# A change to a kernel

A Trainium2 kernel in raw Bass. Each change is traced through the code before it is run; then its result is given, and at the end why.

## The inputs

From the reference program:

~~~python
D_MODEL = 1024
BATCH = 1
SEQ = 256
DEPTH = 1
CHUNK = 64
LEFT_CHUNKS = 8
BAND = LEFT_CHUNKS + 1
N_HEADS = 16
HEAD_DIM = 64
D_ATTN = N_HEADS * HEAD_DIM
MAX_REL = 128
D_RNN = D_MODEL
N_RG_BLOCKS = 16
RG_BLOCK = D_RNN // N_RG_BLOCKS
CONV_W = 4
RG_C = 8.0
D_FF = ((8 * D_MODEL // 3 + 255) // 256) * 256
IN_COLS = 3 * D_ATTN + 2 * D_RNN + 2 * D_MODEL
EPS = 1e-6
NEG_INF = -1e30
DEPTH_2 = 2
N_MIXERS = 2
DN_HEADS = 8
DN_HEAD_DIM = 128
DN_DIM = DN_HEADS * DN_HEAD_DIM
DN_CONV = 4
DN_CHUNK = 64
DN_IN = 4 * DN_DIM + 2 * DN_HEADS
MB_HEADS = 8
MB_HEAD_DIM = D_MODEL // MB_HEADS
MB_DIM = MB_HEADS * MB_HEAD_DIM
MB_BLOCK = 256
MB_TOPK = 3
MB_QCHUNK = 16
D_FF_2 = 4 * D_MODEL
RMS_EPS = 1e-6
N_DN_LAYERS = (DEPTH_2 + 1) // 2
N_MB_LAYERS = DEPTH_2 // 2
_drawn_inputs = setup_inputs
def setup_inputs(seed=0):
    out = dict(first_inputs(seed))
    for name, value in second_inputs(seed + 1).items():
        if name != "x":
            out[name + "_2"] = value
    return out
def setup_inputs(seed=0):
    import zlib
    import numpy as np
    out = dict(_drawn_inputs(seed))
    spreads = {}
    factors = {'b_merge': 32.961,
     'conv_b': 2.708,
     'b_rg_r': 59.542,
     'b_rg_i': 39.567,
     'mix_norm_g_2': 2.701,
     'dn_out_norm_g_2': 5.394,
     'final_norm_g_2': 7.711,
     'mlp_norm_g_2': 8.0}
    for name, (base, spread) in spreads.items():
        noise = np.random.default_rng([zlib.crc32(name.encode()), seed]).standard_normal(out[name].shape)
        drawn = base * np.exp(spread * noise) if base else spread * noise
        out[name] = __import__('jax').numpy.asarray(drawn.astype(out[name].dtype))
    for name, factor in factors.items():
        out[name] = (out[name] * factor).astype(out[name].dtype)
    return out
~~~

## The kernel

This version passes the check below. Parts that the changes do not touch are left out, as marked.

~~~python
from contextlib import ExitStack
import concourse.bass as bass
from concourse import mybir
F32 = mybir.dt.float32
F32R = mybir.dt.float32r
ALU = mybir.AluOpType
ACT = mybir.ActivationFunctionType
AX_X = mybir.AxisListType.X
P = 128
D = 1024
TOK = 256
KB = D // P
TT = TOK // P
SLOTS = 3
CW = 2048
NCOL = CW // KB
KROWS = CW // D
FF1 = 2816
FF2 = 4096
# ... lines 20 to 26 stand in the diff
]
TOTAL = sum(n for _, n in SEGMENTS)
VECTORS = [
    ("norm_mix_g", 8), ("b_merge", 16), ("conv_w", 32), ("conv_b", 8), ("b_rg_r", 8),
    ("b_rg_i", 8), ("rg_lambda", 8), ("norm_ffn_g", 8), ("final_norm_g", 8),
# ... lines 32 to 37 left out
        self.name, self.first, self.n = name, first, n
def plan():
    out, at = {}, 0
# ... lines 41 to 44 left out
class Step:
    def __init__(self, seg, j, i):
        self.seg, self.j, self.i = seg, j, i
        self.base = seg.first + j
        self.slot = self.base % SLOTS
    def _plus(self, n, per):
        return n if self.i is None else self.i * per + n
    @property
    def rel(self):
        return self._plus(self.j, SLOTS)
    def rel_at(self, off):
        return self._plus(self.j + off, SLOTS)
    def count(self, off=0):
        return self._plus(self.base + 1 + off, SLOTS)
    def local(self, off=0, per=1):
        return self._plus((self.j + 1) * per + off, SLOTS * per)
    def uses(self, ahead=0, per=1):
        return self._plus(((self.base + ahead) // SLOTS + 1) * per, per)
def steps(eng, seg, body, head=0, tail=0):
    for j in range(head):
        body(Step(seg, j, None))
    turns = (seg.n - head - tail) // SLOTS
    at = head
    if turns >= 2:
        with eng.Fori(0, turns, 1) as i:
            for j in range(SLOTS):
                body(Step(seg, head + j, i))
        at += turns * SLOTS
    for j in range(at, seg.n):
        body(Step(seg, j, None))
class Chain:
    def __init__(self, sem):
        self.sem, self.n = sem, 0
    def __call__(self, ins):
        self.n += 1
        ins.then_inc(self.sem, 1)
        return self.n
    def wait(self, eng, n=None):
        eng.wait_ge(self.sem, self.n if n is None else n)
def build(nc, a):
    seg = plan()
    K1 = 1024
    base = -(-nc.sbuf_base // 64) * 64
    def sb(name, shape, dt, kib):
        return nc.alloc_sbuf_tensor_at(name, shape, dt, offset=base + int(kib * K1) // 32 * 32)
    RC = sb("RC", [P, 4], F32, 111.3)
# ... lines 91 to 93 left out
    Z = 111.75
# ... lines 95 to 97 left out
    H = sb("H", [P, KB, TOK], F32, 72)
    XH = sb("XH", [P, KB, TOK], F32R, 80)
    XL = sb("XL", [P, KB, TOK], F32R, 88)
# ... lines 101 to 107 stand in the diff
    TAP = sb("TAP", [P, 1, TOK], F32, 107)
    RSTD = sb("RSTD", [P, TOK], F32, 108)
    WBA = sb("WBA", [P, KB, 16], F32, 109)
    EPSC = sb("EPSC", [P, 1], F32, 109.5)
    SP8 = sb("SP8", [P, 8], F32, 109.6)
    NSP8 = sb("NSP8", [P, 8], F32, 109.7)
# ... lines 114 to 118 left out
    SMALL = sb("SMALL", [P, 6, 16], F32, 110.3)
# ... lines 120 to 123 left out
    BEG = sb("BEG", [P, 8], F32, 111.1)
    LAST = sb("LAST", [P, 8], F32, 111.2)
# ... lines 126 to 145 stand in the diff
    HL = sb("HL", [P, 32, TOK], F32R, Z + 32)
    SG = sb("SG", [P, SLOTS, 512], F32, Z + 64)
# ... lines 148 to 175 left out
    ext_dram = nc.dram_tensor("bias_rows", [16, 384], F32, kind="Internal").ap()
    vec_at, at = {}, 0
    for name, n in VECTORS:
        vec_at[name] = at
        at += n
    def vec(name, j):
        return VEC[:, bass.ds(j + vec_at[name], 1)]
    with ExitStack() as ctx:
        PS = ctx.enter_context(nc.psum_tensor("PS", [P, 8, 512], F32))
# ... lines 185 to 188 left out
        hi_done = sem("hi_done")
        lo_done = sem("lo_done")
# ... lines 191 to 197 stand in the diff
          dve pool sg_done hp_done hh_done hl_done tap0 tap1 tap2 tap3 tapped silu_done ba_done beta_done
          ey_done g_ready gc_sum gc_done sm_ready l2sq l2sum l2sd rnc unit_rows l2done b_done b_read dt_ready
# ... lines 200 to 203 left out
        s_ = type("Sems", (), s)
        block = ctx.enter_context(nc.Block())
        def cols(w, c0, n=NCOL):
            return w.rearrange("(k p) n -> p k n", p=P)[:, :, bass.ds(c0, n)]
# ... lines 208 to 215 stand in the diff
            if name == "mv":
                return cols(a["mb_w_in"], rel * NCOL + 2048)
            if name == "mq":
                return cols(a["mb_w_in"], (rel % 2) * D + (rel // 2) * NCOL)
            if name in ("u0", "u1"):
                return cols(a["mlp_w_up"][int(name[1])], rel * NCOL)
# ... lines 222 to 227 left out
        def fetch(eng, st):
            if st.i is not None or st.base >= SLOTS:
                eng.wait_ge(lo_done, st.count(-SLOTS))
            name = st.seg.name
            k = KROWS if name in ("fo", "w0", "w1") else KB
            dst = RAW[:, st.slot, :].rearrange("p (k n) -> p k n", k=k)
            eng.dma_start(dst, source(name, st.rel)).then_inc(raw_in[st.slot], 16)
# ... lines 235 to 238 left out
        def split_hi(act, st, ahead="next"):
            n = ahead_of(st) if ahead == "next" else ahead
            if n is None:
                return
            k = slot_of(st, n)
            act.wait_ge(raw_in[k], st.uses(n, 16))
            if st.i is not None or st.base + n >= SLOTS:
                act.wait_ge(mm_done, st.count(n - SLOTS))
            act.activation(WH[:, k], RAW[:, k], ACT.Copy).then_inc(hi_done, 1)
        def split_lo(dve, st, ahead="next"):
            n = ahead_of(st) if ahead == "next" else ahead
            if n is None:
                return
            k = slot_of(st, n)
            dve.wait_ge(hi_done, st.count(n))
            dve.tensor_tensor(WL[:, k], RAW[:, k], WH[:, k].bitcast(F32), ALU.subtract).then_inc(lo_done, 1)
# ... lines 255 to 261 left out
        def multiply(pe, st, xh, xl, pieces=None, tokens_out=False, between=None):
            pe.wait_ge(lo_done, st.count())
            bank_free(pe, st)
            h = WH[:, st.slot].rearrange("p (k n) -> p k n", k=KB)
            l = WL[:, st.slot].rearrange("p (k n) -> p k n", k=KB)
            for b in range(2):
                if b and between:
                    between()
                out = PS[:, st.slot, b * TOK:(b + 1) * TOK]
                part = slice(b * P, b * P + P)
                for k in range(KB):
                    if pieces is not None and b == 0 and k % 2 == 0:
                        pe.wait_ge(pieces[0], pieces[1] + k // 2 + 1)
                    if tokens_out:
                        mm = product_t(pe, out, xh[:, k, part], xl[:, k, part], h[:, k], l[:, k], k == 0, k == KB - 1)
                    else:
                        mm = product(pe, out, h[:, k, part], l[:, k, part], xh[:, k], xl[:, k], k == 0, k == KB - 1)
            mm.then_inc(mm_done, 1)
# ... lines 280 to 283 left out
        def multiply_rows(pe, st, ready):
# ... lines 285 to 288 left out
            first = st.i is None and st.j == 0
# ... lines 290 to 308 left out
        FINAL = 6
# ... lines 310 to 331 left out
        def norm_high(act, m, p, squares=squares):
            wait_h(act, m, p)
            if m != FINAL:
                for j in (2 * p, 2 * p + 1):
                    ins = act.activation(XH[:, j], H[:, j], ACT.Copy, scale=weight(m, j))
# ... lines 337 to 339 left out
        def norm_low(dve, m, p):
            dve.wait_ge(s_.xh_ready, 4 * m + p + 1)
            for j in (2 * p, 2 * p + 1):
                ins = dve.scalar_tensor_tensor(out=XL[:, j], in0=H[:, j], scalar=weight(m, j), in1=XH[:, j].bitcast(F32),
# ... lines 344 to 371 left out
        def norm_root(act, m):
            act.wait_ge(s_.sum_done, m + 1)
            if m == 2:
                act.activation(SDC[:, 0:2], PS[:, 4, 0:4].rearrange("p (c x) -> p c x", x=2)[:, :, 0], ACT.Sqrt,
                               bias=EPSC[:], scale=1.0 / D).then_inc(s_.sd_done, 1)
                act.wait_ge(s_.second_in, 1)
                act.activation(SDC[:, 2:4], SDC[:, 2:4], ACT.Sqrt, bias=EPSC[:], scale=1.0 / D).then_inc(s_.sd_done, 1)
            elif m == FINAL:
                act.activation(RH[:], PS[:, 4, 0:TOK], ACT.Sqrt, bias=EPSC[:], scale=1.0 / D).then_inc(s_.sd_done, 1)
            else:
                act.activation(SDC[:, 0:2], PS[:, 4, 0:2], ACT.Sqrt, bias=EPSC[:], scale=1.0 / D).then_inc(s_.sd_done, 1)
# ... lines 383 to 392 left out
        def norm_scale(dve, ch, m):
# ... lines 394 to 416 left out
        def by_rows(n):
            return RSTD[:, None, :].to_broadcast([P, n, TOK])
        def scale_rows(dve, sg, m):
            for b in range(4):
                if b < 3:
                    dve.wait_ge(s_.rows_done, 3 * h4_no[sg.name] - 2 + b)
                else:
                    dve.wait_ge(mm_done, sg.first + sg.n)
# ... lines 425 to 431 left out
        def add_rows(pool, sg):
            for b in range(4):
                pool.wait_ge(s_.rows_scaled, 4 * h4_no[sg.name] - 3 + b)
                hb = H[:, 2 * b:2 * b + 2, :]
                ins = pool.tensor_tensor(hb, hb, XN[:, 2 * b:2 * b + 2, :], ALU.add)
                if b < SLOTS:
                    ins.then_inc(freed[b], sum(1 for c in range(sg.first, sg.first + sg.n) if c % SLOTS == b))
                else:
                    ins.then_inc(s_.h4, 1)
        SCALE = {False: 64.0 ** -0.5, True: 128.0 ** -0.5}
        OUTB = (7, 3, 4, 7)
        def heads(n):
            for e in range(2):
                if n < 8:
                    rows_, j = slice(64 * e, 64 * e + 64), n
                    yield 2 * n + e, QK[rows_, j], QK[rows_, 8 + j], slice((2 * n + e) * 64, (2 * n + e) * 64 + 64), PS[rows_, 7, 0:TOK]
                else:
                    h = 2 * (n - 8) + e
                    yield h, QK[:, h], QK[:, 8 + h], slice(h * P, h * P + P), PS[:, OUTB[n - 8], e * TOK:(e + 1) * TOK]
        def attn_scores(pe, n):
            for e, (_, q, k, _, _) in enumerate(heads(n)):
                pe.matmul(PS[:, 3 + e, 0:P], q[:, 0:P], k[:, 0:P], start=True, stop=True)
                mm = pe.matmul(PS[:, 3 + e, P:384], q[:, P:TOK], k[:, 0:TOK], start=True, stop=True)
            mm.then_inc(s_.scored, 1)
        def attn_shift(dve, ch, n):
# ... lines 457 to 468 left out
            for e in range(2):
                for t, w in ((0, P), (1, TOK)):
                    ch.wait(dve, ch.n - 3)
                    ch(dve.tensor_reduce(out=NMX[:, 2 * e + t:2 * e + t + 1], in_=PR[:, e, P * t:P * t + w],
                                         axis=AX_X, op=ALU.max))
            ch.wait(dve)
            dve.tensor_scalar(NMX[:], NMX[:], -SCALE[True] if moba else -1.0, None, ALU.mult).then_inc(s_.shifted, 1)
        def attn_exp(act, n):
            act.wait_ge(s_.shifted, n + 1)
            for e in range(2):
                for t, w in ((0, P), (1, TOK)):
                    i = 2 * e + t
                    pr = PR[:, e, P * t:P * t + w]
                    act.activation(pr, pr, ACT.Exp, bias=NMX[:, i:i + 1], scale=SCALE[True] if n >= 8 else 1.0,
                                   accum_out=SUM[:, i:i + 1]).then_inc(s_.exped, 1)
        def attn_scale(dve, ch, n):
            dve.wait_ge(s_.exped, 4 * n + 4)
            ch(dve.reciprocal(RSUM[:], SUM[:]))
            ch.wait(dve)
            for e in range(2):
                for t, w in ((0, P), (1, TOK)):
                    pr = PR[:, e, P * t:P * t + w]
                    dve.tensor_scalar(pr, pr, RSUM[:, 2 * e + t:2 * e + t + 1], None, ALU.mult).then_inc(s_.scaled, 1)
        def attn_turn(pe, n):
            pe.wait_ge(s_.scaled, 4 * n + 4)
            if n:
                pe.wait_ge(s_.pt_ready, 2 * n)
            for e in range(2):
                for b in range(3):
                    mm = pe.transpose(PS[:, 5 + e, P * b:P * b + P], PR[:, e, P * b:P * b + P], IDENT[:])
            mm.then_inc(s_.turned, 1)
        def turned_to(n):
            return PT if n < 8 else PTM[:, n - 8]
        def attn_pt(act, n):
            act.wait_ge(s_.turned, n + 1)
            for e in range(2):
                act.activation(turned_to(n)[:, e], PS[:, 5 + e, 0:384], ACT.Copy).then_inc(s_.pt_ready, 1)
        def attn_pv(pe, n):
            pe.wait_ge(s_.pt_ready, 2 * n + 2)
            if n in (9, 10):
                pe.wait_ge(s_.shifted, 12)
            elif n:
                pe.wait_ge(s_.ol_done, 9 if n == 11 else n)
            for e, (_, _, _, vc, out) in enumerate(heads(n)):
                pt = turned_to(n)
                pe.matmul(out[:, 0:P], VT[:, 0, vc], pt[:, e, 0:P], start=True, stop=True, skip_group_check=True)
                pe.matmul(out[:, P:TOK], VT[:, 0, vc], pt[:, e, P:TOK], start=True, stop=False, skip_group_check=True)
                mm = pe.matmul(out[:, P:TOK], VT[:, 1, vc], pt[:, e, TOK:384], start=False, stop=True, skip_group_check=True)
            mm.then_inc(s_.pv_done, 1)
        def out_blocks(n):
            if n < 8:
                return slice(n, n + 1), PS[:, 7, 0:TOK].rearrange("p (c t) -> p c t", c=1)
            return slice(2 * (n - 8), 2 * (n - 8) + 2), PS[:, OUTB[n - 8], :].rearrange("p (c t) -> p c t", c=2)
        def attn_oh(act, n):
            act.wait_ge(s_.pv_done, n + 1)
            b, ps = out_blocks(n)
            act.activation(OH[:, b], ps, ACT.Copy).then_inc(s_.oh_done, 1)
        def attn_ol(dve, n):
            dve.wait_ge(s_.oh_done, n + 1)
            b, ps = out_blocks(n)
            dve.tensor_tensor(OL[:, b], ps, OH[:, b].bitcast(F32), ALU.subtract).then_inc(s_.ol_done, 1)
# ... lines 530 to 532 left out
        def moba_step(t):
            return Step(seg["mq"], t, None) if t < 8 else Step(seg["mv"], t - 8, None)
        def two(ap):
            return ap.rearrange("p (c t) -> p c t", c=2)
        def bank(st):
            return two(PS[:, st.slot, :])
        @block.sync
        def _(sp):
# ... lines 541 to 547 stand in the diff
            sp.wait_ge(s_.out_done, 64)
        @block.gpsimd
        def _(pool):
            pc = Chain(s_.pool)
            pc(pool.memset(ONES[:], 1.0))
            pool.memset(EPSC[:], EPS).then_inc(s_.const, 1)
# ... lines 554 to 565 stand in the diff
            pool.wait_ge(s_.row_in, 48)
            fg, g3 = vec_at["final_norm_g"], vec_at["mix_norm_g_2"]
            pc(pool.memset(W2[:, :, 0:1], 1.0))
            pc(pool.tensor_tensor(W2[:, :, 1], VEC[:, fg:fg + KB], VEC[:, fg:fg + KB], ALU.mult))
            pc(pool.tensor_tensor(G23[:], VEC[:, fg:fg + KB], VEC[:, g3:g3 + KB], ALU.mult))
            pc.wait(pool)
            pool.tensor_tensor(WBA[:], WBA[:], G23[:, :, None].to_broadcast([P, KB, 16]), ALU.mult).then_inc(s_.prep, 1)
            norm_add(pool, pc, 0)
            iot = nc.alloc_sbuf_tensor_at("IOT", [P, TOK], mybir.dt.int32, offset=base + int((Z + 89) * K1))
            pc(pool.iota(iot[:], pattern=[[1, TOK]], base=-P, channel_multiplier=-1))
            pc.wait(pool)
            pc(pool.tensor_copy(NALI[:], iot[:]))
# ... lines 578 to 589 stand in the diff
                    pc.wait(pool)
                    pc(pool.tensor_scalar(TAP[:, 0], XR[:, j, t:t + TOK], vec("conv_w", 8 * t + j), 1.0, ALU.mult, ALU.mult))
                    pc.wait(pool)
                    ins = pool.tensor_tensor(XN[:, j], XN[:, j], TAP[:, 0], ALU.add)
                    if t < 3:
                        pc(ins)
# ... lines 596 to 606 stand in the diff
            pool.wait_ge(s_.gl_done, 1)
            for p in range(4):
# ... lines 609 to 614 stand in the diff
            pc(pool.memset(LM[:], 1.0))
            pc.wait(pool)
            pc(pool.affine_select(out=TRI[:], in_=TRI[:], compare_op=ALU.is_ge, fill=0.0, base=0,
                                  pattern=[[1, P]], channel_multiplier=-1))
            pc(pool.affine_select(out=NEGL[:], in_=NEGL[:], compare_op=ALU.is_gt, fill=NEG, base=0,
                                  pattern=[[-1, P]], channel_multiplier=1))
            pc(pool.affine_select(out=NEGU[:], in_=NEGU[:], compare_op=ALU.is_ge, fill=NEG, base=0,
                                  pattern=[[1, P]], channel_multiplier=-1))
            for l in range(7):
# ... lines 624 to 626 left out
                pc.wait(pool)
                pc(pool.affine_select(out=m[:, :, 0, :], in_=m[:, :, 0, :], compare_op=ALU.is_ge, fill=0.0, base=-w,
                                      pattern=[[-2 * w, P // (2 * w)], [0, w]], channel_multiplier=1))
                pc.wait(pool)
                pc(pool.affine_select(out=m[:, :, 0, :], in_=m[:, :, 0, :], compare_op=ALU.is_ge, fill=0.0, base=2 * w - 1,
                                      pattern=[[2 * w, P // (2 * w)], [0, w]], channel_multiplier=-1))
            norm_add(pool, pc, 1)
            add_rows(pool, seg["fo"])
            pool.wait_ge(mm_done, seg["fo"].first + seg["fo"].n)
            pc.wait(pool)
            pool.memset(UQ[:, :, 0:3], 0.0).then_inc(s_.uq_zero, 1)
            def last_tap(st):
                w = VEC[:, bass.ds(st.rel_at(-1) * 2 + vec_at["dn_conv_w_2"] + 72, 2), None].to_broadcast([P, 2, TOK])
                y = QKV[:, bass.ds(st.rel_at(-1) * 2, 2), :]
                pool.wait_ge(freed[slot_of(st, -1)], st.uses(-1))
                if st.i is not None or st.j > 1:
                    pool.wait_ge(s_.tapped, st.local(-2))
                pool.tensor_tensor(TAP2[:], UQ[:, bass.ds(st.rel_at(-1) * 2, 2), 3:TOK + 3], w, ALU.mult).then_inc(s_.tap3, 1)
# ... lines 645 to 659 left out
            for l in range(7):
                for g in range(4):
# ... lines 662 to 669 left out
                    pool.tensor_tensor(CM[:, 4 * g:4 * g + 4], AM[:, 4 * g:4 * g + 4],
                                       LM[:, l, None, :].to_broadcast([P, 4, P]), ALU.mult).then_inc(s_.c_done, 1)
            pool.wait_ge(s_.zs_done, 4)
            pool.tensor_scalar(ZS[:], ZS[:], vec("dn_out_norm_g_2", 0), 1.0, ALU.mult, ALU.mult).then_inc(s_.zg_done, 1)
# ... lines 674 to 678 left out
        def hidden_hi(act, st, width):
            k = slot_of(st, -1)
            act.activation(hid(HH, st, width), HP[:, k, 0:width * TOK].rearrange("p (c t) -> p c t", c=width),
                           ACT.Copy).then_inc(s_.hh_done, 1)
# ... lines 683 to 690 left out
        def silu_ready(act, st):
            act.wait_ge(freed[slot_of(st, -1)], st.uses(-1))
# ... lines 693 to 697 left out
        def _(act):
            act.dma_start(VEC[:], a["vectors"]).then_inc(s_.vec_in, 16)
            act.dma_start(EXT[:, 127:384], a["rel_reversed"]).then_inc(s_.tab_in, 16)
            act.dma_start(AROW[:], a["dn_a_log"].partition_broadcast(P)).then_inc(s_.row_in, 16)
            act.dma_start(DTB[:], a["dn_dt_bias"].partition_broadcast(P)).then_inc(s_.row_in, 16)
            act.dma_start(WBA[:], cols(a["dn_w_in"], 4096, 16)).then_inc(s_.row_in, 16)
            act.wait_ge(s_.vec_in, 16)
            first = Step(seg["qk"], 0, None)
            for p in range(4):
                norm_high(act, 0, p, squares=False)
            split_hi(act, first, 0)
            for p in range(4):
                squares(act, 0, p)
            split_hi(act, first, 1)
            act.wait_ge(s_.wri_zero, 1)
# ... lines 713 to 715 left out
                    act.dma_start(WRI[64 * e:64 * e + 64, r, :, 64 * e:64 * e + 64],
                                  a[w].rearrange("(j e) d f -> e d j f", e=2)[e]).then_inc(s_.wri_in, 16)
# ... lines 718 to 743 stand in the diff
                act.wait_ge(s_.gates_done, 2 * j + 1)
                act.activation(RR[:, j], RR[:, j], ACT.Exp, scale=NSP8[:, j:j + 1]).then_inc(s_.ea_done, 1)
# ... lines 746 to 775 stand in the diff
            def mix_high(p):
                act.wait_ge(s_.mix_ready, p + 1)
                act.activation(OH[:, 2 * p:2 * p + 2], MIX[:, 2 * p:2 * p + 2], ACT.Copy).then_inc(s_.mh_done, 1)
            for st in (Step(seg["ro"], j, None) for j in range(4)):
                split_hi(act, st)
# ... lines 781 to 790 left out
            def gate(st):
# ... lines 792 to 799 left out
                act.activation(SG[:, st.slot, 0:TOK], SG[:, st.slot, 0:TOK], ACT.Silu).then_inc(s_.sg_done, 1)
# ... lines 801 to 814 left out
            def tap0(st):
                for b in range(2):
                    blk = st.rel_at(-1) * 2 + b
                    act.activation(QKV[:, bass.ds(blk, 1), :], UQ[:, bass.ds(blk, 1), 0:TOK], ACT.Copy,
                                   scale=vec("dn_conv_w_2", blk)).then_inc(s_.tap0, 1)
# ... lines 820 to 822 left out
            def dq(st):
# ... lines 824 to 830 left out
                if st.i is None and st.j == 1:
                    act.wait_ge(s_.ba_done, 1)
                    for c in range(TT):
                        act.activation(BETA[:, 8 * c:8 * c + 8], PS[:, 3, 256 + 16 * c:264 + 16 * c], ACT.Sigmoid,
                                       scale=RC[:, c:c + 1]).then_inc(s_.beta_done, 1)
# ... lines 836 to 929 left out
        def _(dve):
            ch = Chain(s_.dve)
            def softplus(n, ready):
                v = [SMALL[:, i, 0:n] for i in range(6)]
                ch.wait(dve)
                dve.scalar_tensor_tensor(out=v[1], in0=v[0], scalar=-1.0, in1=v[0], op0=ALU.mult, op1=ALU.max).then_inc(s_.ey_done, 1)
                dve.wait_ge(s_.sm_ready, ready)
                ch(dve.tensor_scalar(v[2], v[1], 2.0, None, ALU.add))
                ch.wait(dve)
                ch(dve.reciprocal(v[2], v[2]))
                ch.wait(dve)
                ch(dve.tensor_tensor(v[2], v[2], v[1], ALU.mult))
                ch.wait(dve)
                ch(dve.tensor_tensor(v[3], v[2], v[2], ALU.mult))
                ch.wait(dve)
                ch(dve.tensor_scalar(v[4], v[3], 1.0 / 17, None, ALU.mult))
                for k in range(7, 0, -1):
                    ch.wait(dve)
                    ch(dve.scalar_tensor_tensor(out=v[4], in0=v[4], scalar=1.0 / (2 * k + 1), in1=v[3], op0=ALU.add, op1=ALU.mult))
                ch.wait(dve)
                ch(dve.scalar_tensor_tensor(out=v[4], in0=v[4], scalar=1.0, in1=v[2], op0=ALU.add, op1=ALU.mult))
                ch(dve.tensor_scalar(v[5], v[0], 0.0, None, ALU.max))
                ch.wait(dve)
                ch(dve.scalar_tensor_tensor(out=v[5], in0=v[4], scalar=2.0, in1=v[5], op0=ALU.mult, op1=ALU.add))
                ch.wait(dve)
                return v[5]
            def read_out(st, out, by=None):
                dve.wait_ge(mm_done, st.count())
                dve.tensor_tensor(out, bank(st), by_rows(2) if by is None else by, ALU.mult).then_inc(freed[st.slot], 1)
            dve.wait_ge(s_.vec_in, 16)
            first = Step(seg["qk"], 0, None)
            for p in range(4):
# ... lines 962 to 994 stand in the diff
                dve.wait_ge(s_.th_done, 4 * h + 4)
                ch(dve.tensor_tensor(MU[:, hb], RR[:, hb], RR[:, hb], ALU.mult))
                ch.wait(dve)
                dve.scalar_tensor_tensor(out=MU[:, hb], in0=MU[:, hb], scalar=1.0, in1=TH[:, hb], op0=ALU.add,
                                         op1=ALU.mult).then_inc(s_.mu_ready, 1)
            def scan(h):
# ... lines 1001 to 1025 stand in the diff
                dve.tensor_tensor(XL[:, blk], XN[:, blk], XH[:, blk].bitcast(F32), ALU.subtract).then_inc(s_.y_done, 1)
            def mix_lo(p):
                blk = slice(2 * p, 2 * p + 2)
                dve.wait_ge(s_.mh_done, p + 1)
                dve.tensor_tensor(OL[:, blk], MIX[:, blk], OH[:, blk].bitcast(F32), ALU.subtract).then_inc(s_.ml_done, 1)
            for st in (Step(seg["ro"], j, None) for j in range(4)):
# ... lines 1032 to 1035 left out
                dve.wait_ge(mm_done, st.count())
                dve.tensor_tensor(MU[:, blk], bank(st), GAB[:, 8 + 2 * st.j:10 + 2 * st.j], ALU.mult).then_inc(freed[st.slot], 1)
                dve.wait_ge(freed[st.slot], st.base // SLOTS + 1)
                dve.tensor_tensor(MIX[:, blk], MIX[:, blk], MU[:, blk], ALU.add).then_inc(s_.mix_ready, 1)
            mix_lo(3)
            def residual(name, m):
                for st in (Step(seg[name], j, None) for j in range(4)):
# ... lines 1043 to 1046 left out
                    dve.wait_ge(mm_done, st.count())
                    dve.tensor_tensor(hb, hb, bank(st), ALU.add).then_inc(freed[st.slot], 1)
# ... lines 1049 to 1084 left out
            def dq(st):
# ... lines 1086 to 1088 left out
                if st.i is None and st.j == 1:
# ... lines 1090 to 1093 left out
                    sp = softplus(16, 3)
# ... lines 1095 to 1243 left out
            dve.wait_ge(s_.sd_done, FINAL + 2)
            ch(dve.reciprocal(RSTD[:], RH[:]))
            ch.wait(dve)
            for p in range(4):
                for j in (2 * p, 2 * p + 1):
                    ins = dve.scalar_tensor_tensor(out=XN[:, j], in0=H[:, j], scalar=weight(FINAL, j), in1=RSTD[:],
                                                   op0=ALU.mult, op1=ALU.mult)
                ins.then_inc(s_.xout, 1)
        @block.tensor
        def _(pe):
            def times_x(m, tokens_out=False):
                def body(st):
                    if st.i is not None:
                        return multiply(pe, st, XH, XL, None, tokens_out)
                    multiply(pe, st, XH, XL, None if st.j else (s_.xl_ready, 4 * m), tokens_out,
# ... lines 1259 to 1299 stand in the diff
            steps(pe, seg["wo"], lambda st: multiply(pe, st, OH, OL, (s_.ml_done, 0) if st.j == 0 else None))
            steps(pe, seg["fi"], times_x(1), head=2)
            banks_free(pe, seg["fo"])
            steps(pe, seg["fo"], lambda st: multiply_rows(pe, st, st.local(0, 2)), head=1, tail=1)
# ... lines 1304 to 1538 left out
~~~

## The check

Each version is built for the chip and then run in the instruction-level simulator with its race detector on. The run must end, and the outputs must be finite and agree with the reference within bounds. A version can fail by a data race, a semaphore race, a deadlock, NaN or inf, wrong values, a read of memory that it has not written, or a refusal by the build. The simulator fills memory that was never written with NaN and refuses most reads of bytes that still belong to an earlier tile.

## Change 1, to the kernel above

~~~diff
--- before.py
+++ after.py
@@ -20,7 +20,7 @@
 NEG = -1.0e30
 EPS = 1e-6
 SEGMENTS = [
-    ("qk", 8), ("v", 4), ("xg", 8), ("gab", 8), ("ao", 4), ("ro", 4), ("wo", 4),
+    ("xr", 4), ("qk", 8), ("v", 4), ("gr", 4), ("gab", 8), ("ao", 4), ("ro", 4), ("wo", 4),
     ("fi", FF1 // P), ("fo", FF1 // P // KROWS),
     ("dq", 12), ("dz", 4), ("do", 4), ("u0", 16), ("w0", 16),
     ("mq", 8), ("mv", 4), ("mo", 4), ("u1", 16), ("w1", 16),
@@ -101,7 +101,6 @@
     XN = sb("XN", [P, KB, TOK], F32, 96)
     VEC = sb("VEC", [P, NVEC], F32, 104)
     IDENT = sb("IDENT", [P, P], F32, 105)
-    FLIP = sb("FLIP", [P, P], F32, Z + 88.25)
     ONES = sb("ONES", [P, P], F32, 105.5)
     NALI = sb("NALI", [P, TOK], F32, 106)
     RH = sb("RH", [P, TOK], F32, 107)
@@ -126,20 +125,19 @@
     QK = sb("QK", [P, 16, TOK], F32, Z + 0)
     VT = sb("VT", [P, TT, D], F32, Z + 16)
     BIAS = sb("BIAS", [P, 16, TOK], F32, Z + 24)
-    BREV = sb("BREV", [P, 16, TOK], F32, Z + 40)
-    OH = sb("OH", [P, KB, TOK], F32R, Z + 40)
-    OL = sb("OL", [P, KB, TOK], F32R, Z + 48)
+    OH = sb("OH", [P, KB, TOK], F32R, Z + 64.25)
+    OL = sb("OL", [P, KB, TOK], F32R, Z + 72.25)
     XR = sb("XR", [P, KB, TOK + 3], F32, Z + 56)
-    GR = sb("GR", [P, KB, TOK], F32, Z + 64.25)
+    GR = sb("GR", [P, KB, TOK], F32, Z + 56)
     WRI = sb("WRI", [P, 2, KB, P], F32, Z + 72.25)
-    PR = sb("PR", [P, 2, 384], F32, Z + 80.25)
+    PR = sb("PR", [P, 2, 384], F32, Z + 88.25)
     PTM = sb("PTM", [P, 4, 2, 384], F32, Z + 24)
-    PT = sb("PT", [P, 2, 384], F32, Z + 83.25)
-    EXT = sb("EXT", [16, 384], F32, Z + 86.25)
-    GAB = sb("GAB", [P, 16, TOK], F32, Z + 0)
-    RR = sb("RR", [P, KB, TOK], F32, Z + 24)
-    RI = sb("RI", [P, KB, TOK], F32, Z + 32)
-    TH = sb("TH", [P, KB, TOK], F32, Z + 56)
+    PT = sb("PT", [P, 2, 384], F32, Z + 91.25)
+    EXT = sb("EXT", [16, 384], F32, Z + 80.25)
+    GAB = sb("GAB", [P, 16, TOK], F32, Z + 40)
+    RR = sb("RR", [P, KB, TOK], F32, Z + 40)
+    RI = sb("RI", [P, KB, TOK], F32, Z + 48)
+    TH = sb("TH", [P, KB, TOK], F32, Z + 64.25)
     MIX = sb("MIX", [P, KB, TOK], F32, Z + 16)
     MU = sb("MU", [P, KB, TOK], F32, Z + 80.25)
     HH = sb("HH", [P, 32, TOK], F32R, Z + 0)
@@ -191,7 +189,7 @@
         mm_done = sem("mm_done")
         freed = [sem(f"freed{s}") for s in range(SLOTS)]
         names = """rows_scaled vec_in wri_in kq_done tr_done on2 tab_in ext_ready ext_out bias_in row_in out_done const wri_zero
-          flip_ready bias_masked bias_turned bias_ready sq_done sq_added sum_done sd_done second_in rc_ready
+          bias_masked sq_done sq_added sum_done sd_done second_in rc_ready
           rows_ready rh_ready xh_ready xl_ready rows_done h4 h2 prep gab_done sg_in zs_done xout scored
           shifted exped scaled turned pt_ready pv_done oh_done ol_done conv_done rg_done gates_done th_done
           ea_done mu_ready rt_done ri_done scanned gl_done hs_ready yh_done y_done mix_ready mh_done ml_done
@@ -208,8 +206,8 @@
         def rows(w, r0):
             return w.rearrange("(k p) n -> p k n", p=P)[:, bass.ds(r0, KROWS), :]
         def source(name, rel):
-            if name in ("qk", "v", "xg", "gab"):
-                first = {"qk": 0, "v": 2048, "xg": 3072, "gab": 5120}[name]
+            if name in ("xr", "qk", "v", "gr", "gab"):
+                first = {"xr": 3072, "qk": 0, "v": 2048, "gr": 4096, "gab": 5120}[name]
                 return cols(a["w_in"], rel * NCOL + first)
             if name == "dq" or name == "dz":
                 return cols(a["dn_w_in"], rel * NCOL + (3072 if name == "dz" else 0))
@@ -541,7 +539,7 @@
             for p in range(4):
                 sp.dma_start(H[:, 2 * p:2 * p + 2], a["x"].rearrange("(j p) t -> p j t", p=P)[:, 2 * p:2 * p + 2]).then_inc(x_in[p], 16)
             for name, n in SEGMENTS:
-                steps(sp, seg[name], lambda st: fetch(sp, st), head=SLOTS if name == "qk" else 0)
+                steps(sp, seg[name], lambda st: fetch(sp, st), head=SLOTS if name == "xr" else 0)
             for p in range(4):
                 sp.wait_ge(s_.xout, p + 1)
                 sp.dma_start(a["out"].rearrange("(j p) t -> p j t", p=P)[:, 2 * p:2 * p + 2], XN[:, 2 * p:2 * p + 2]).then_inc(s_.out_done, 16)
@@ -554,12 +552,9 @@
             pc(pool.memset(WRI[:], 0.0))
             pool.memset(XR[:, :, 0:3], 0.0).then_inc(s_.wri_zero, 1)
             pc(pool.memset(IDENT[:], 0.0))
-            pc(pool.memset(FLIP[:], 0.0))
             pc.wait(pool)
             pool.affine_select(out=IDENT[:], in_=IDENT[:], compare_op=ALU.not_equal, fill=1.0, base=0,
                                pattern=[[-1, P]], channel_multiplier=1).then_inc(s_.const, 1)
-            pool.affine_select(out=FLIP[:], in_=FLIP[:], compare_op=ALU.not_equal, fill=1.0, base=1 - P,
-                               pattern=[[1, P]], channel_multiplier=1).then_inc(s_.flip_ready, 1)
             pool.wait_ge(s_.tab_in, 16)
             pool.tensor_copy(EXT[:, 0:127], EXT[:, 127:128].to_broadcast([16, 127])).then_inc(s_.ext_ready, 1)
             pool.wait_ge(s_.vec_in, 16)
@@ -578,12 +573,9 @@
             pc.wait(pool)
             pool.affine_select(out=NALI[:], in_=NALI[:], compare_op=ALU.is_ge, fill=NEG, base=P,
                                pattern=[[-1, TOK]], channel_multiplier=1).then_inc(s_.const, 1)
-            pool.wait_ge(s_.bias_in, 16)
-            pool.wait_ge(s_.const, 3)
-            pool.memset(BREV[64:P, :, 192:TOK], NEG).then_inc(s_.bias_masked, 1)
             for j in range(KB):
                 if j % 2 == 0:
-                    c = seg["xg"].first + j // 2
+                    c = seg["xr"].first + j // 2
                     pool.wait_ge(freed[c % SLOTS], c // SLOTS + 1)
                 pc(pool.tensor_scalar(XN[:, j], XR[:, j, 0:TOK], vec("conv_w", j), vec("conv_b", j), ALU.mult, ALU.add))
                 for t in range(1, 4):
@@ -596,11 +588,13 @@
                     else:
                         ins.then_inc(s_.conv_done, 1)
                         pool.wait_ge(s_.conv_done, j + 1)
+            pool.wait_ge(s_.bias_in, 16)
+            pool.memset(BIAS[0:64, :, 192:TOK], NEG).then_inc(s_.bias_masked, 1)
+            for j in range(KB):
+                pool.wait_ge(s_.gates_done, 2 * j + 2)
+                pc(pool.tensor_tensor(RI[:, j], RI[:, j], XN[:, j], ALU.mult))
+            pc.wait(pool)
             for h in range(2):
-                for j in range(4 * h, 4 * h + 4):
-                    pool.wait_ge(s_.gates_done, 2 * j + 2)
-                    pc(pool.tensor_tensor(RI[:, j], RI[:, j], XN[:, j], ALU.mult))
-                pc.wait(pool)
                 pool.wait_ge(s_.rt_done, h + 1)
                 hb = slice(4 * h, 4 * h + 4)
                 pool.tensor_tensor(RI[:, hb], RI[:, hb], MU[:, hb], ALU.mult).then_inc(s_.ri_done, 1)
@@ -609,6 +603,7 @@
                 pool.wait_ge(s_.scanned, 2 * p + 2)
                 blk = slice(2 * p, 2 * p + 2)
                 pool.tensor_tensor(XN[:, blk], XN[:, blk], GR[:, blk], ALU.mult).then_inc(s_.hs_ready, 1)
+            pool.wait_ge(s_.pv_done, 8)
             pc(pool.memset(TRI[:], 1.0))
             pc(pool.memset(NEGL[:], 0.0))
             pc(pool.memset(NEGU[:], 0.0))
@@ -718,26 +713,7 @@
             act.wait_ge(s_.ext_ready, 1)
             act.dma_start(ext_dram, EXT[:]).then_inc(s_.ext_out, 16)
             act.wait_ge(s_.ext_out, 16)
-            act.dma_start(BREV[:], bass.AP(tensor=ext_dram.tensor, offset=0, ap=[[1, P], [384, 16], [1, TOK]])).then_inc(s_.bias_in, 16)
-            def qk(st):
-                split_hi(act, st)
-                if st.i is None and st.j == 0:
-                    act.wait_ge(s_.const, 1)
-                    norm_root(act, 0)
-                if st.i is None and st.j == 2:
-                    act.wait_ge(s_.ey_done, 1)
-                    act.activation(SMALL[:, 1, 0:8], SMALL[:, 1, 0:8], ACT.Exp, scale=-1.0).then_inc(s_.sm_ready, 1)
-                    for n in range(8):
-                        act.wait_ge(s_.bias_turned, n + 1)
-                        act.activation(BIAS[:, 2 * n:2 * n + 2], two(PS[:, 6 + n % 2, :]), ACT.Copy).then_inc(s_.bias_ready, 1)
-            steps(act, seg["qk"], qk, head=SLOTS)
-            steps(act, seg["v"], lambda st: split_hi(act, st))
-            for st in (Step(seg["xg"], j, None) for j in range(8)):
-                split_hi(act, st)
-                attn_exp(act, st.j)
-                if st.j:
-                    attn_oh(act, st.j - 1)
-                attn_pt(act, st.j)
+            act.dma_start(BIAS[:], bass.AP(tensor=ext_dram.tensor, offset=P - 1, ap=[[-1, P], [384, 16], [1, TOK]])).then_inc(s_.bias_in, 16)
             def sigmoid(out, ps, bias):
                 return act.activation(out, ps, ACT.Sigmoid, bias=bias)
             def decay(j):
@@ -746,30 +722,53 @@
             def root(h):
                 act.wait_ge(s_.mu_ready, h + 1)
                 act.activation(MU[:, 4 * h:4 * h + 4], MU[:, 4 * h:4 * h + 4], ACT.Sqrt).then_inc(s_.rt_done, 1)
-            for st in (Step(seg["gab"], j, None) for j in range(8)):
-                j = st.j
-                split_hi(act, st)
-                if j == 0:
-                    attn_oh(act, 7)
-                    act.activation(GR[:], GR[:], ACT.Gelu_apprx_tanh).then_inc(s_.gl_done, 1)
-                if j == 5:
-                    for b in range(4):
-                        decay(b)
+            def gate_pair(j):
                 act.wait_ge(s_.rg_done, j + 1)
                 sigmoid(RR[:, j], PS[:, 3 + j % 2, 0:TOK], vec("b_rg_r", j)).then_inc(s_.gates_done, 1)
                 sigmoid(RI[:, j], PS[:, 3 + j % 2, TOK:512], vec("b_rg_i", j)).then_inc(s_.gates_done, 1)
-                act.wait_ge(freed[st.slot], st.uses())
-                sigmoid(GAB[:, 2 * j], GAB[:, 2 * j], vec("b_merge", 2 * j))
-                sigmoid(GAB[:, 2 * j + 1], GAB[:, 2 * j + 1], vec("b_merge", 2 * j + 1)).then_inc(s_.gab_done, 1)
                 act.wait_ge(s_.gates_done, 2 * j + 1)
                 act.activation(TH[:, j], RR[:, j], ACT.Tanh, scale=SP8[:, j:j + 1]).then_inc(s_.th_done, 1)
+            def merge_gate(c):
+                st = Step(seg["gab"], c, None)
+                act.wait_ge(freed[st.slot], st.uses())
+                for j in (2 * c, 2 * c + 1):
+                    ins = sigmoid(GAB[:, j], GAB[:, j], vec("b_merge", j))
+                ins.then_inc(s_.gab_done, 1)
+            for st in (Step(seg["xr"], j, None) for j in range(4)):
+                split_hi(act, st)
+                if st.j == 0:
+                    act.wait_ge(s_.const, 1)
+                    norm_root(act, 0)
+                if st.j == 2:
+                    act.wait_ge(s_.ey_done, 1)
+                    act.activation(SMALL[:, 1, 0:8], SMALL[:, 1, 0:8], ACT.Exp, scale=-1.0).then_inc(s_.sm_ready, 1)
+            for st in (Step(seg["qk"], j, None) for j in range(8)):
+                split_hi(act, st)
+                gate_pair(st.j)
+            for st in (Step(seg["v"], j, None) for j in range(4)):
+                split_hi(act, st)
+                if st.j == 0:
+                    for b in range(8):
+                        decay(b)
+                if st.j == 1:
+                    root(0)
+                    root(1)
+            for st in (Step(seg["gr"] if j < 4 else seg["gab"], j % 4, None) for j in range(8)):
+                n = st.j if st.seg is seg["gr"] else st.j + 4
+                split_hi(act, st)
+                attn_exp(act, n)
+                if n:
+                    attn_oh(act, n - 1)
+                attn_pt(act, n)
+            for st in (Step(seg["gab"], j, None) for j in range(4, 8)):
+                split_hi(act, st)
+                if st.j == 4:
+                    attn_oh(act, 7)
+                    act.activation(GR[:], GR[:], ACT.Gelu_apprx_tanh).then_inc(s_.gl_done, 1)
+                merge_gate(2 * st.j - 8)
+                merge_gate(2 * st.j - 7)
             for st in (Step(seg["ao"], j, None) for j in range(4)):
                 split_hi(act, st)
-                if st.j == 0:
-                    for b in range(4, 8):
-                        decay(b)
-                    root(0)
-                    root(1)
             for p in range(4):
                 act.wait_ge(s_.hs_ready, p + 1)
                 act.activation(XH[:, 2 * p:2 * p + 2], XN[:, 2 * p:2 * p + 2], ACT.Copy).then_inc(s_.yh_done, 1)
@@ -962,33 +961,6 @@
                 norm_low(dve, 0, p)
             split_lo(dve, first, 0)
             split_lo(dve, first, 1)
-            def qk(st):
-                split_lo(dve, st)
-                if st.i is None and st.j == 0:
-                    norm_scale(dve, ch, 0)
-                read_out(st, QK[:, bass.ds(st.rel * 2, 2), :])
-                if st.i is None and st.j == 1:
-                    lam = vec_at["rg_lambda"]
-                    ch(dve.tensor_scalar(SMALL[:, 0, 0:8], VEC[:, lam:lam + 8], -1.0, None, ALU.mult))
-                    sp = softplus(8, 1)
-                    ch(dve.tensor_scalar(SP8[:], sp, 8.0, None, ALU.mult))
-                    ch(dve.tensor_scalar(NSP8[:], sp, -8.0, None, ALU.mult))
-            steps(dve, seg["qk"], qk, head=SLOTS)
-            def read_v(st):
-                read_out(st, VT[:, :, bass.ds(st.rel * NCOL, NCOL)], RC[:, 0:2, None].to_broadcast([P, TT, NCOL]))
-            def v(st):
-                split_lo(dve, st)
-                read_v(st)
-            steps(dve, seg["v"], v)
-            dve.wait_ge(s_.bias_ready, 8)
-            for st in (Step(seg["xg"], j, None) for j in range(8)):
-                j = st.j
-                attn_shift(dve, ch, j)
-                split_lo(dve, st)
-                attn_scale(dve, ch, j)
-                read_out(st, XR[:, 2 * j:2 * j + 2, 3:TOK + 3] if j < 4 else GR[:, 2 * j - 8:2 * j - 6])
-                if j:
-                    attn_ol(dve, j - 1)
             def one_less_square(h):
                 hb = slice(4 * h, 4 * h + 4)
                 dve.wait_ge(s_.ea_done, 4 * h + 4)
@@ -1001,25 +973,53 @@
                 dve.wait_ge(s_.ri_done, h + 1)
                 for b in range(4 * h, 4 * h + 4):
                     dve.tensor_tensor_scan(XN[:, b], RR[:, b], RI[:, b], 0.0, ALU.mult, ALU.add).then_inc(s_.scanned, 1)
-            for st in (Step(seg["gab"], j, None) for j in range(8)):
+            def read_v(st):
+                read_out(st, VT[:, :, bass.ds(st.rel * NCOL, NCOL)], RC[:, 0:2, None].to_broadcast([P, TT, NCOL]))
+            for st in (Step(seg["xr"], j, None) for j in range(4)):
                 split_lo(dve, st)
                 if st.j == 0:
+                    norm_scale(dve, ch, 0)
+                    dve.wait_ge(s_.wri_zero, 1)
+                read_out(st, XR[:, 2 * st.j:2 * st.j + 2, 3:TOK + 3])
+                if st.j == 1:
+                    lam = vec_at["rg_lambda"]
+                    ch(dve.tensor_scalar(SMALL[:, 0, 0:8], VEC[:, lam:lam + 8], -1.0, None, ALU.mult))
+                    sp = softplus(8, 1)
+                    ch(dve.tensor_scalar(SP8[:], sp, 8.0, None, ALU.mult))
+                    ch(dve.tensor_scalar(NSP8[:], sp, -8.0, None, ALU.mult))
+            for st in (Step(seg["qk"], j, None) for j in range(8)):
+                split_lo(dve, st)
+                read_out(st, QK[:, 2 * st.j:2 * st.j + 2])
+            for st in (Step(seg["v"], j, None) for j in range(4)):
+                split_lo(dve, st)
+                if st.j == 1:
+                    one_less_square(0)
+                    one_less_square(1)
+                read_v(st)
+                if st.j == 3:
+                    scan(0)
+            dve.wait_ge(s_.bias_masked, 1)
+            for st in (Step(seg["gr"] if j < 4 else seg["gab"], j % 4, None) for j in range(8)):
+                n = st.j if st.seg is seg["gr"] else st.j + 4
+                attn_shift(dve, ch, n)
+                split_lo(dve, st)
+                attn_scale(dve, ch, n)
+                read_out(st, GR[:, 2 * n:2 * n + 2] if n < 4 else GAB[:, 2 * n - 8:2 * n - 6])
+                if n:
+                    attn_ol(dve, n - 1)
+                if n == 1:
+                    scan(1)
+            for st in (Step(seg["gab"], j, None) for j in range(4, 8)):
+                split_lo(dve, st)
+                if st.j == 4:
                     attn_ol(dve, 7)
-                dve.wait_ge(mm_done, st.count())
-                dve.tensor_tensor(GAB[:, 2 * st.j:2 * st.j + 2], bank(st), by_rows(2), ALU.mult).then_inc(freed[st.slot], 1)
-                if st.j == 5:
-                    one_less_square(0)
+                read_out(st, GAB[:, 2 * st.j:2 * st.j + 2])
             for st in (Step(seg["ao"], j, None) for j in range(4)):
                 j = st.j
                 split_lo(dve, st)
                 dve.wait_ge(mm_done, st.count())
                 dve.wait_ge(s_.gab_done, 8)
                 dve.tensor_tensor(MIX[:, 2 * j:2 * j + 2], bank(st), GAB[:, 2 * j:2 * j + 2], ALU.mult).then_inc(freed[st.slot], 1)
-                if j == 0:
-                    one_less_square(1)
-                if j == 1:
-                    scan(0)
-                    scan(1)
             for p in range(4):
                 blk = slice(2 * p, 2 * p + 2)
                 dve.wait_ge(s_.yh_done, p + 1)
@@ -1259,41 +1259,37 @@
                              between=lambda: norm_point(pe, m, 2 * st.j))
                     norm_point(pe, m, 2 * st.j + 1)
                 return body
-            def qk(st):
-                if st.i is None and st.j == 1:
+            for st in (Step(seg["xr"], j, None) for j in range(4)):
+                if st.j == 1:
                     pe.wait_ge(s_.const, 2)
                 times_x(0)(st)
-                if st.i is None and st.j == 2:
-                    pe.wait_ge(s_.bias_masked, 1)
-                    pe.wait_ge(s_.flip_ready, 1)
-                    for n in range(8):
-                        if n >= 2:
-                            pe.wait_ge(s_.bias_ready, n - 1)
-                        pe.matmul(two(PS[:, 6 + n % 2, :]), FLIP[:], BREV[:, 2 * n:2 * n + 2], start=True, stop=True).then_inc(s_.bias_turned, 1)
-            steps(pe, seg["qk"], qk, head=SLOTS)
-            steps(pe, seg["v"], lambda st: multiply(pe, st, XH, XL, tokens_out=True))
-            c = seg["xg"].first - 1
-            pe.wait_ge(freed[c % SLOTS], c // SLOTS + 1)
-            attn_scores(pe, 0)
-            for st in (Step(seg["xg"], j, None) for j in range(8)):
-                multiply(pe, st, XH, XL)
-                if st.j:
-                    attn_pv(pe, st.j - 1)
-                attn_turn(pe, st.j)
-                if st.j < 7:
-                    attn_scores(pe, st.j + 1)
             pe.wait_ge(s_.wri_in, 64)
-            for st in (Step(seg["gab"], j, None) for j in range(8)):
+            for st in (Step(seg["qk"], j, None) for j in range(8)):
                 j = st.j
                 multiply(pe, st, XH, XL)
-                if j == 0:
-                    attn_pv(pe, 7)
                 pe.wait_ge(s_.conv_done, j + 1)
                 if j >= 2:
                     pe.wait_ge(s_.gates_done, 2 * j - 2)
                 for r in range(2):
                     mm = pe.matmul(PS[:, 3 + j % 2, r * TOK:(r + 1) * TOK], WRI[:, r, j], XN[:, j], start=True, stop=True)
                 mm.then_inc(s_.rg_done, 1)
+            steps(pe, seg["v"], lambda st: multiply(pe, st, XH, XL, tokens_out=True))
+            c = seg["gr"].first - 1
+            pe.wait_ge(freed[c % SLOTS], c // SLOTS + 1)
+            pe.wait_ge(s_.gates_done, 16)
+            attn_scores(pe, 0)
+            for st in (Step(seg["gr"] if j < 4 else seg["gab"], j % 4, None) for j in range(8)):
+                n = st.j if st.seg is seg["gr"] else st.j + 4
+                multiply(pe, st, XH, XL)
+                if n:
+                    attn_pv(pe, n - 1)
+                attn_turn(pe, n)
+                if n < 7:
+                    attn_scores(pe, n + 1)
+            for st in (Step(seg["gab"], j, None) for j in range(4, 8)):
+                multiply(pe, st, XH, XL)
+                if st.j == 4:
+                    attn_pv(pe, 7)
             pe.wait_ge(s_.ol_done, 8)
             steps(pe, seg["ao"], lambda st: multiply(pe, st, OH, OL))
             steps(pe, seg["ro"], lambda st: multiply(pe, st, XH, XL, (s_.y_done, 0) if st.j == 0 else None))
~~~

### Trace

1. The hunks in order, without judgement.
   - SEGMENTS: "qk","v","xg" become "xr"(4),"qk"(8),"v"(4),"gr"(4). The first indices become xr 0, qk 4, v 12, gr 16, gab 20, ao 28.
   - Buffers: FLIP and BREV go. OH, OL, GR, PR, PT, EXT, GAB, RR, RI and TH move inside the Z area.
   - Semaphores: `flip_ready`, `bias_turned` and `bias_ready` go.
   - `source`: xr from column 3072, gr from 4096.
   - Sync: `head=SLOTS` moves to "xr".
   - Pool: FLIP setup goes; the BIAS mask moves after the convolution and its `const` 3 wait goes; the RI product becomes one loop; `pv_done` 8 is awaited before TRI.
   - Scalar: BIAS is loaded with a partition step of -1; gates move to qk, decay and root to v, attention to gr plus half of gab.
   - Vector: same reordering, with new waits on `wri_zero` and `bias_masked`.
   - Tensor: same reordering, `FLIP` matmuls gone, `gates_done` 16 awaited before scores.

2. Segment counts. 4+8+4+4+8 = 28, against 8+4+8+8 = 28 before, so every segment from "ao" on keeps its first index. xr has 4 tiles of 256 columns from 3072, and gr starts at 4096, matching the 1024-column split of the old xg. This is consistent.

3. Fetches. For "xr", `head=SLOTS` unrolls j = 0, 1, 2 with base 0, 1, 2 and no wait. `(4-3)//3` is 0 turns, so j = 3 follows with base 3 and `eng.wait_ge(lo_done, st.count(-SLOTS))` = 1. "qk" then runs two loop turns from base 4: its first trip waits `lo_done` ≥ 4+1-3 = 2, and its slot is 1. Until `lo_done` moves, each of raw_in[0], raw_in[1] and raw_in[2] can reach only 16.

4. Normalisation on the tensor queue. Does shortening the segment carrying `times_x(0)` from 8 tiles to 4 lose a `norm_point`? For "fi" the same body runs with `head=2` and then a loop that returns early, so the first two steps, points 0 to 3, already serve norm 1. xr gives points 0 to 7.

5. Start of the pipeline on the scalar queue. Before its segments the queue runs `first = Step(seg["qk"], 0, None)`, then four `norm_high` calls, then `split_hi(act, first, 0)`. No hunk contains these lines: the scalar hunk begins just after, at the EXT store. The name "qk" still exists, so nothing fails to build. Which tile does `first` now denote? `seg["qk"].first` is 4, so `base` = 4 and `slot` = 1.

6. Values of that first split. `n` is 0, given explicitly. `act.wait_ge(raw_in[k], st.uses(n, 16))` asks for (4//3+1)*16 = 32. By its use elsewhere `slot_of` names slot 1, but its body is left out; step 3 caps all three `raw_in` semaphores at 16, so the choice does not matter. Next, `st.base + n >= SLOTS` is 4 ≥ 3, so `mm_done` ≥ 4+1-3 = 2 is awaited also. Neither was required in the old order, where base was 0 and the wait was for 16.

7. Can anything satisfy the 32? The second increment of raw_in[1] comes from the fetch of base 4. That sits behind the fetch of base 3, which needs `lo_done` ≥ 1. Only `split_lo` increments `lo_done`. On the vector queue, `first` is likewise `Step(seg["qk"], 0, None)`, and the context lines `split_lo(dve, first, 0)` and `split_lo(dve, first, 1)` remain. The first waits `hi_done` ≥ `count(0)` = 5. `hi_done` is incremented by `split_hi` alone, whose first call is the one blocked in step 6. So the cycle is: scalar waits for the fetch, the fetch waits for vector, vector waits for scalar.

8. Could another engine break it? The tensor queue's first `multiply` waits `lo_done` ≥ 1, so `mm_done` stays 0. The printed calls give no other route to tiles 0 and 1: inside the xr loop `split_hi(act, st)` comes later on the same queue and looks ahead. The Trainium skill's PSUM page describes the scalar and vector queues as strict FIFO, so a later split cannot pass the blocked one. The cycle holds on every schedule.

9. Does another fault come before it? Up to the blocked point the scalar queue issues the small loads and `norm_high`. EXT at Z+80.25 takes 1.5 KiB and ends at Z+81.75; WRI ends at Z+80.25, so the pool's early `memset(WRI[:], 0.0)` does not touch it. XR's zeroed columns lie at Z+56 to Z+64.09, below TH and OH at Z+64.25. No unordered pair appears among these early accesses.

10. IOT stays at Z+89 and now lies under PR (Z+88.25 to Z+91.25). Is its read ordered before PR's first write? The pool copies IOT into NALI and passes `pc.wait(pool)` before it reaches the mask; vector waits `dve.wait_ge(s_.bias_masked, 1)` before `attn_shift`. That closes it.

11. GR and XR share Z+56. GR is first written at gr tile 0, after `bias_masked`; the pool issues that mask after `conv_done` 8, so the XR reads are over.

12. GAB shares RR and RI at Z+40. Attention tiles n = 4 to 7 write GAB blocks 0 to 7, exactly RR's bytes, after `scan(1)` at n = 1, with vector's own `ch.wait(dve)` of `attn_scale` in between. RI's bytes are written only in the later gab loop. The scalar reads of RR end before: `mu_ready`, `rt_done` and `ri_done` lie between them and the scans.

13. The zeros in XR[:, :, 0:3] are ordered for the convolution by vector's new `dve.wait_ge(s_.wri_zero, 1)` before its read-out and the `freed` wait on the pool. Gate matmuls reuse banks 3 and 4 under `gates_done` ≥ 2j-2, and `gates_done` 16 covers the change to scores.

14. Weighing. The moved buffers examined close. The one certain fault is the stale `first` on two queues, which makes the pipeline begin at tile 4 while tiles 0 and 1 are never split. Scalar should stall on a `raw_in` wait of 32, vector on `hi_done` 5, sync on `lo_done` 1, and tensor on `lo_done` 1. The forecast is a deadlock at the very start, before any output exists.

Verdict before the run: it deadlocks (chance of passing: 2 in 100).

### Result

The version was refused by the build.

~~~text
ValueError: I-1231: neuron-cc cannot compile the DMA traced at kernel.py:716. Its source access pattern on bias_rows is [[-1, 128], [384, 16], [1, 256]] ([step, count] in elements, after Bass reshaped it to match the other side), starting at element 127. Dim 0 has a step of -1, and only a later dim may step backwards through DRAM. Issue one DMA for each step of dim 0, or copy in forward order and reorder afterwards (a matmul with a flipped identity reverses the partitions of finite values).
  line 1533, in kernel: r = run_bass_kernel_spmd(nc, [maps], core_ids=[0])
~~~

## Trying a fix

The build refuses the DMA into `BIAS`: its source on `bias_rows` is [[-1, 128], [384, 16], [1, 256]] from element 127, and dim 0 may not step backwards through DRAM. The change's `offset=P - 1, ap=[[-1, P], ...` line sets it off; it replaced the forward load and `FLIP` matmuls. The repair tried here is to supply `ext[h, 127 - p + k]` with a forward partition step. Storing 128 copies of the 16 by 384 table, 6144 elements apart, gives a step of 6144 - 1 = 6143. This keeps `FLIP` and `BREV` gone and needs one load instead of 128 DMAs. Step 7's deadlock was hidden behind the refusal: both `first` lines still name "qk", base 4, and must name "xr", base 0.

~~~diff
--- before.py
+++ after.py
@@ -172,5 +172,5 @@
     DOL = sb("DOL", [P, KB, TOK], F32R, Z + 8)
     OSQ = sb("OSQ", [P, KB, TOK], F32, Z + 56.5)
-    ext_dram = nc.dram_tensor("bias_rows", [16, 384], F32, kind="Internal").ap()
+    ext_dram = nc.dram_tensor("bias_rows", [P, 16, 384], F32, kind="Internal").ap()
     vec_at, at = {}, 0
     for name, n in VECTORS:
@@ -698,5 +698,5 @@
             act.dma_start(WBA[:], cols(a["dn_w_in"], 4096, 16)).then_inc(s_.row_in, 16)
             act.wait_ge(s_.vec_in, 16)
-            first = Step(seg["qk"], 0, None)
+            first = Step(seg["xr"], 0, None)
             for p in range(4):
                 norm_high(act, 0, p, squares=False)
@@ -712,7 +712,7 @@
                                   a[w].rearrange("(j e) d f -> e d j f", e=2)[e]).then_inc(s_.wri_in, 16)
             act.wait_ge(s_.ext_ready, 1)
-            act.dma_start(ext_dram, EXT[:]).then_inc(s_.ext_out, 16)
+            act.dma_start(ext_dram.rearrange("p h m -> h p m"), EXT[:, None, :].to_broadcast([16, P, 384])).then_inc(s_.ext_out, 16)
             act.wait_ge(s_.ext_out, 16)
-            act.dma_start(BIAS[:], bass.AP(tensor=ext_dram.tensor, offset=P - 1, ap=[[-1, P], [384, 16], [1, TOK]])).then_inc(s_.bias_in, 16)
+            act.dma_start(BIAS[:], bass.AP(tensor=ext_dram.tensor, offset=P - 1, ap=[[16 * 384 - 1, P], [384, 16], [1, TOK]])).then_inc(s_.bias_in, 16)
             def sigmoid(out, ps, bias):
                 return act.activation(out, ps, ACT.Sigmoid, bias=bias)
@@ -957,5 +957,5 @@
                 dve.tensor_tensor(out, bank(st), by_rows(2) if by is None else by, ALU.mult).then_inc(freed[st.slot], 1)
             dve.wait_ge(s_.vec_in, 16)
-            first = Step(seg["qk"], 0, None)
+            first = Step(seg["xr"], 0, None)
             for p in range(4):
                 norm_low(dve, 0, p)
~~~

The load's last element is 127 + 127*6143 + 15*384 + 255 = 786303, inside 128*6144 = 786432, and every step is forward. `ext_out` still orders the store before the load. With base 0 the first split asks `raw_in` for 16 and `hi_done` for 1, so the cycle opens. The risks are the repeated SBUF source of the store, and an overlap or a missing order in the moved buffers that neither fault let the run reach. Chance of passing: 77 in 100.

The patched version passed the check.

The run confirms that the build accepts the forward source and that the outputs agree; the patched version was not run on a chip. The patch cures the fault and keeps `FLIP` and `BREV` gone. It gives up a small `bias_rows`: 128 copies, 3 MiB instead of 24 KiB, are now stored. The two `first` lines were mended in the same try, so no run shows the stall by itself.

## Why change 1 failed

The rule comes from the message alone: the outermost dim of a DRAM pattern may not step backwards, though a later one may. The outermost dim here is the partition of `BIAS`, so the source step of -1 from one partition to the next runs into it directly.

Before the change, `BREV` was loaded with `[1, P]` and the reversal was done on the chip, by the matmul with `FLIP`.

On a chip. The build refuses this version, so no program exists and nothing reaches a chip.

The trace in hindsight. Step 1 recorded "BIAS is loaded with a partition step of -1", but no later step tested it. Step 9 asked whether another fault comes first, but it stopped at the blocked split, which the scalar queue reaches before the BIAS load, and looked only for overlapping bytes. That the build accepts the new pattern was assumed; the words "nothing fails to build" in step 5 hold only for the name "qk". The printed diff gave the cue: the old code spent eight `FLIP` matmuls on the reversal, and the change drops them for `[-1, P]`.

Step 14 therefore ranked a run-time stall first, although a refused build comes earlier. Steps 5 to 8, which derive the stall, recount correctly from the printed lines. It was never run by itself, and the patched version does not have it, because both queues start at "xr".

To carry over. When a change brings in a DMA with a negative step through DRAM, check which dim of the DRAM pattern carries that step: by the message, dim 0 may not step backwards. Settle such build rules before ranking run-time faults.
